# A change to a kernel

A Trainium2 kernel in raw Bass. Each change is traced through the code before it is run; then its result is given, and at the end why.

## The inputs

From the reference program:

~~~python
D_MODEL = 1024
BATCH = 1
SEQ = 512
DEPTH = 2
CHUNK = 64
Q_BLOCK = 128
ROPE_THETA = 10000.0
NORM_EPS = 1e-6
A_HEADS = 4
A_QK_DIM = 64
A_V_DIM = 2 * A_QK_DIM
B_HEADS = 8
B_Q_RANK = 256
B_KV_RANK = 128
B_NOPE_DIM = 64
B_ROPE_DIM = 32
B_V_DIM = 64
C_HEADS = 16
C_HEAD_DIM = 64
C_WIDTH = C_HEADS * C_HEAD_DIM
A_Q_COLS = A_HEADS * 2 * A_QK_DIM
A_V_COLS = A_HEADS * A_V_DIM
AB_IN_SPLITS = (A_Q_COLS, A_Q_COLS, A_V_COLS, B_Q_RANK, B_KV_RANK, B_ROPE_DIM)
AB_IN_DIM = sum(AB_IN_SPLITS)
AB_OUT_DIM = A_HEADS * A_V_DIM + B_HEADS * B_V_DIM
D_FF = ((8 * D_MODEL // 3 + 255) // 256) * 256
N_EVEN = (DEPTH + 1) // 2
N_ODD = DEPTH // 2
kernel_name = "hybrid_diff_mla_stickbreak_trunk"
_drawn_inputs = setup_inputs
def setup_inputs(seed: int = 0) -> dict:
    key = jax.random.key(seed)
    keys = list(jax.random.split(key, 32))
    def dense(shape, fan_in):
        return jax.random.normal(keys.pop(), shape, jnp.float32) * fan_in ** -0.5
    def gain(shape):
        return 1.0 + 0.02 * jax.random.normal(keys.pop(), shape, jnp.float32)
    return {
        "x": jax.random.normal(keys.pop(), (BATCH, SEQ, D_MODEL), jnp.float32),
        "norm_mix": gain((DEPTH, D_MODEL)),
        "norm_ffn": gain((DEPTH, D_MODEL)),
        "ab_w_in": dense((N_EVEN, D_MODEL, AB_IN_DIM), D_MODEL),
        "a_q_norm": gain((N_EVEN, A_QK_DIM)),
        "a_k_norm": gain((N_EVEN, A_QK_DIM)),
        "a_lambda": 0.1 * jax.random.normal(keys.pop(), (N_EVEN, 4, A_QK_DIM), jnp.float32),
        "a_out_norm": gain((N_EVEN, A_V_DIM)),
        "b_q_a_norm": gain((N_EVEN, B_Q_RANK)),
        "b_w_q_b": dense((N_EVEN, B_Q_RANK, B_HEADS * (B_NOPE_DIM + B_ROPE_DIM)), B_Q_RANK),
        "b_kv_a_norm": gain((N_EVEN, B_KV_RANK)),
        "b_w_kv_b": dense((N_EVEN, B_KV_RANK, B_HEADS * (B_NOPE_DIM + B_V_DIM)), B_KV_RANK),
        "b_q_nope_norm": gain((N_EVEN, B_NOPE_DIM)),
        "b_q_rope_norm": gain((N_EVEN, B_ROPE_DIM)),
        "b_k_nope_norm": gain((N_EVEN, B_NOPE_DIM)),
        "b_k_rope_norm": gain((N_EVEN, B_ROPE_DIM)),
        "ab_w_out": dense((N_EVEN, AB_OUT_DIM, D_MODEL), AB_OUT_DIM),
        "c_w_in": dense((N_ODD, D_MODEL, 3 * C_WIDTH), D_MODEL),
        "c_w_out": dense((N_ODD, C_WIDTH, D_MODEL), C_WIDTH),
        "ffn_w_gate": dense((DEPTH, D_MODEL, D_FF), D_MODEL),
        "ffn_w_up": dense((DEPTH, D_MODEL, D_FF), D_MODEL),
        "ffn_w_down": dense((DEPTH, D_FF, D_MODEL), D_FF),
    }
def setup_inputs(seed=0):
    import zlib
    import numpy as np
    out = dict(_drawn_inputs(seed))
    spreads = {}
    factors = {'norm_ffn': 3.15,
     'a_q_norm': 4.466,
     'a_k_norm': 5.018,
     'a_out_norm': 4.832,
     'b_q_a_norm': 8.0,
     'b_kv_a_norm': 8.0,
     'b_q_nope_norm': 8.0,
     'b_q_rope_norm': 8.0,
     'b_k_nope_norm': 8.0,
     'b_k_rope_norm': 8.0}
    for name, (base, spread) in spreads.items():
        noise = np.random.default_rng([zlib.crc32(name.encode()), seed]).standard_normal(out[name].shape)
        drawn = base * np.exp(spread * noise) if base else spread * noise
        out[name] = jnp.asarray(drawn.astype(out[name].dtype))
    for name, factor in factors.items():
        out[name] = (out[name] * factor).astype(out[name].dtype)
    return out
~~~

## The kernel

This version passes the check below. Parts that the changes do not touch are left out, as marked.

~~~python
import math
import numpy as np
import concourse.bass as bass
from concourse import mybir
F32 = mybir.dt.float32
F32R = mybir.dt.float32r
ALU = mybir.AluOpType
ACT = mybir.ActivationFunctionType
AX = mybir.AxisListType.X
P = 128
D = 1024
SEQ = 512
KT = D // P
NB = SEQ // P
# ... lines 15 to 18 left out
A_HEADS, A_DIM = 4, 64
B_HEADS, B_NOPE, B_ROPE, B_V = 8, 64, 32, 64
B_QK = B_NOPE + B_ROPE
# ... lines 22 to 48 left out
V_GAIN = 0
V_AO, V_BQL, V_BKVL, V_BQ, V_BK, V_LAM = 32, 33, 35, 36, 37, 38
V_N = 42
T_M = 0
T_Y = 48
T_A = 96
Z_LAT = 144
Z_B0 = 160
Z_B1 = 208
Z_Q = 256
Z_K = 288
# ... lines 60 to 63 left out
T_E = 448
T_MX = 452
T_NM = 460
T_L = 468
# ... lines 68 to 73 left out
T_BQ = 488
T_EPS = 489
T_EQ = 490
# ... lines 77 to 91 left out
def trunk(nc, xt, w_ab, w_in, w_down, mats, masks_a, masks_c, tabs, rows, vecs, out):
    cursor = [nc.sbuf_base]
    def place(name, shape, dt, at=None):
# ... lines 95 to 101 left out
    def pair(name, shape, at=None):
# ... lines 103 to 120 left out
    (mhi, mlo), _ = pair("mixed", [P, KT, SEQ])
    qb, _ = place("qb", [P, B_HEADS, NB, B_QK], F32)
    kb, _ = place("kb", [P, B_HEADS, NB, B_NOPE], F32)
    vb0 = cursor[0]
    vb, _ = place("vb", [P, NB, B_HEADS, 2 * B_V], F32R)
# ... lines 126 to 131 left out
    tq, _ = place("tq", [P, NB, 2 * A_DIM], F32)
    tk, _ = place("tk", [P, NB, 2 * A_DIM], F32)
    tbq, _ = place("tbq", [P, NB, 2 * B_ROPE], F32)
    tbk, _ = place("tbk", [P, NB, 2 * B_ROPE], F32)
    t2, _ = place("t2", [P, 2 * NB * 2 * A_DIM], F32)
    assert cursor[0] <= nc.sbuf_usable_end, cursor[0]
    half = 4 * KT * SEQ
    q0 = phase0 + 2 * half
    assert vb0 == phase0 + 2 * half + 4 * B_HEADS * NB * (B_QK + B_NOPE)
# ... lines 141 to 147 left out
    rawt, end = place("rawt", [P, NB * 2 * (A_DIM + B_ROPE)], F32, at=q0)
    rawg, end = place("rawg", [P, 4 * (A_DIM + B_ROPE)], F32, at=end)
    rawm, end = place("rawm", [P, 2, 256 + SEQ], F32, at=end)
    assert end <= q0 + 4 * B_HEADS * NB * B_QK
# ... lines 152 to 158 left out
    qa, _ = place("qa", [P, 2, NB, 4 * A_DIM], F32, at=phase0)
    ka, _ = place("ka", [P, 2, NB, 4 * A_DIM], F32, at=phase0 + half)
    vsize = 4 * NB * 2 * P
    kb0 = q0 + 4 * B_HEADS * NB * B_QK
    vahi = [place(f"va{n}_hi", [P, NB, 2 * P], F32R, at=at)[0] for n, at in enumerate((q0, q0 + vsize))]
    valo = [place(f"va{n}_lo", [P, NB, 2 * P], F32R, at=at)[0] for n, at in enumerate((kb0, q0 + 2 * vsize))]
# ... lines 165 to 167 left out
    assert end <= bq0 + 4 * (4 * SEQ + 4 * NB * A_DIM + 4 * NB * B_ROPE)
    e1, end = place("e1", [P, TWS], F32, at=h0)
    on, end = place("on", [P, SEQ], F32, at=end)
# ... lines 171 to 202 left out
    def S(name):
        if name not in sems:
            sems[name] = nc.alloc_semaphore(name)
        return sems[name]
    def wait(eng, name, value):
        if not isinstance(value, int) or value > 0:
            eng.wait_ge(S(name), value)
    M = {n: mat[:, i, :] for i, n in enumerate(MATS)}
    def v(col, n=1, rows=P):
# ... lines 212 to 224 left out
    def load_chunk(sp, g, s, src, width, at=0):
        wait(sp, "w_lo", g - (WSLOTS - 1))
        sp.dma_start(wraw[:, s, at:at + width], src).then_inc(S(f"w_in{s}"), 16)
    def split_hi(act, g, s, use, width=W_IN, at=0):
        act.wait_ge(S(f"w_in{s}"), 16 * use)
        wait(act, "chunk_done", g - (WSLOTS - 1))
        nc.scalar.activation(whi[:, s, at:at + width], wraw[:, s, at:at + width], ACT.Copy).then_inc(S("w_hi"), 1)
    def hi_static(act, g):
        if g < N_CHUNKS:
            split_hi(act, g, slot(g), g // WSLOTS + 1, width_of(g), token_at(g))
    def hi_at(act, g0, i, step):
        split_hi(act, g0 + i * step, slot(g0), g0 // WSLOTS + 1 + i * (step // WSLOTS))
    def split_lo(pool, g, s, width, at=0):
# ... lines 238 to 263 left out
    def project_tiles(pe, g, out_bank, src_hi, src_lo, tiles):
        pe.wait_ge(S("w_lo"), g + 1)
        for kt in tiles:
# ... lines 267 to 275 left out
    m_lo = [mlo[:, k, :] for k in range(KT)]
    SUM = {n: i for i, n in enumerate(("x", "o0", "o1", "o2", "o3", "n1", "n2", "n3"))}
    ROOT = {n: i for i, n in enumerate(("lat", "b0", "b1", "q0", "k0", "k1", "q1", "o0", "o1", "o2", "o3", "n1", "n2",
# ... lines 279 to 286 left out
    def rs_mean_dve(dve, name, scale, b):
        dve.wait_ge(S("rs_sum"), SUM[name] + 1)
        nc.vector.tensor_scalar(tiny[:, T_M:T_M + NB], bank[b][:, 0:NB], scale, EPS, ALU.mult,
                                ALU.add).then_inc(S("rs_mean"), 1)
    def rs_act(act, name, n):
        r = ROOT[name]
        m, y = tiny[:, T_M:T_M + n], tiny[:, T_Y:T_Y + n]
        act.wait_ge(S("rs_mean"), r + 1)
        nc.scalar.activation(y, m, ACT.Ln).then_inc(S("rs_ln"), 1)
        act.wait_ge(S("rs_ln"), r + 1)
        nc.scalar.activation(y, y, ACT.Exp, scale=-0.5).then_inc(S("rs_exp"), 1)
    def rs_newton_dve(dve, name, n, at):
        r = ROOT[name]
        m, y, a = (tiny[:, t:t + n] for t in (T_M, T_Y, T_A))
        n_before = 2 * (r if r < ROOT["b0"] else r - len(POOL_ROOTS))
        dve.wait_ge(S("rs_exp"), r + 1)
        wait(dve, "rs_root", r)
# ... lines 304 to 307 left out
        nc.vector.scalar_tensor_tensor(tiny[:, at:at + n], a, 1.5, y, ALU.add, ALU.mult).then_inc(S("rs_root"), 1)
    POOL_ROOTS = ("b0", "b1", "q0", "k0", "k1", "q1")
    def rs_newton_pool(pool, name, n, at):
        r, i = ROOT[name], 3 * POOL_ROOTS.index(name)
        m, y, a = (tiny[:, t:t + n] for t in (T_M, T_Y, T_A))
        pool.wait_ge(S("rs_exp"), r + 1)
        pool.wait_ge(S("rs_root"), r)
        nc.gpsimd.tensor_tensor(a, m, y, ALU.mult).then_inc(S("rs_pool"), 1)
        pool.wait_ge(S("rs_pool"), i + 1)
        nc.gpsimd.tensor_tensor(a, a, y, ALU.mult).then_inc(S("rs_pool"), 1)
        pool.wait_ge(S("rs_pool"), i + 2)
        nc.gpsimd.tensor_scalar(a, a, -0.5, 1.5, ALU.mult, ALU.add).then_inc(S("rs_pool"), 1)
        pool.wait_ge(S("rs_pool"), i + 3)
        nc.gpsimd.tensor_tensor(tiny[:, at:at + n], a, y, ALU.mult).then_inc(S("rs_root"), 1)
    def rs_spread_pe(pe, name, b):
        pe.wait_ge(S("rs_root"), ROOT[name] + 1)
# ... lines 324 to 328 left out
    def norm_act(act, n, d):
        nc.scalar.activation(hhi[:, d, :], x[:, d, :], ACT.Copy,
                             scale=v(V_GAIN + KT * n + d)).then_inc(S("norm_hi"), 1)
# ... lines 332 to 338 left out
    def norm_pool(pool, n, d):
# ... lines 340 to 344 left out
        nc.gpsimd.tensor_tensor(ssum[:], sqn[:, 0, :] if d == 1 else ssum[:], sqn[:, d % 4, :],
                                ALU.add).then_inc(S("norm_sum"), 1)
    def norm_sum_dve(dve, n, d):
# ... lines 348 to 352 left out
        nc.vector.tensor_tensor(ssum[:], sqn[:, 0, :] if d == 1 else ssum[:], sqn[:, d % 4, :],
                                ALU.add).then_inc(S("norm_sum"), 1)
# ... lines 355 to 373 left out
    def out_early_pe(pe, g0, L, d, tiles):
        project_tiles(pe, g0 + d, out_bank(d), m_hi, m_lo, tiles)
# ... lines 376 to 385 left out
    def out_act(act, g0, L, n):
        for d in range(KT):
            if d < 5:
                hi_static(act, g0 + d + 3)
            act.wait_ge(S("out_x"), L * KT + d + 1)
            norm_act(act, n, d)
            if d >= 5:
                hi_static(act, g0 + d + 3)
    def out_dve(dve, g0, L, n):
        for d in range(KT):
            dve.wait_ge(S("chunk_done"), g0 + d + 1)
            nc.vector.tensor_tensor(x[:, d, :], out_bank(d), x[:, d, :],
                                    ALU.add).then_inc(S("out_x"), 1)
# ... lines 399 to 409 left out
    def ffn_pe(pe, L, n):
        g_first = (G_FFN0, G_FFN1)[L]
        for s in range(2):
            g0 = g_first + s * FFN_HALF
            def gate_up(f, j):
                for c in range(2):
# ... lines 416 to 420 left out
                    elif s:
                        pe.wait_ge(*at_net(L, "yu"[c], f + (HALF_F - 2)))
                    project(pe, g, sl, bank[2 * j + c][:], h_hi, h_lo)
            if s == 0:
                for f in range(3):
                    for c in range(2):
# ... lines 427 to 431 left out
                        elif 2 * f + c == SUM_AFTER[L] + 1:
# ... lines 433 to 465 left out
    def ffn_act(act, L, n_next):
        g_first = (G_FFN0, G_FFN1)[L]
        for s in range(2):
# ... lines 469 to 486 left out
            for d in range(KT):
# ... lines 488 to 490 left out
                hi_static(act, g0 + 2 * HALF_F + d + 3)
    def ffn_dve(dve, L, n, n_next):
        g_first = (G_FFN0, G_FFN1)[L]
        norm_rstd_dve(dve, n, 7)
        for s in range(2):
# ... lines 496 to 509 left out
            for d in range(KT):
# ... lines 511 to 514 left out
                nc.vector.tensor_tensor(x[:, d, :], b[:], x[:, d, :], ALU.add).then_inc(S("net_x"), 1)
                if s and n_next is not None:
                    norm_dve(dve, n_next, d)
    A_SCALE = A_DIM ** -0.5
# ... lines 519 to 527 left out
    def col(t, n=1):
        return tiny[:, t:t + n]
# ... lines 530 to 563 left out
    def lat_mean_dve(dve):
        dve.wait_ge(S("rs_sum"), SUM["x"] + 1)
        nc.vector.tensor_scalar(col(T_M + 3 * NB, NB), bank[4][:, 0:NB], 1.0 / D, EPS, ALU.mult,
                                ALU.add).then_inc(S("l_eps"), 1)
        dve.wait_ge(S("l_eps"), 1)
        for t, scale in ((T_E, EPS), (T_EQ, EPS / A_SCALE ** 2)):
            nc.vector.tensor_scalar(col(t, NB), col(T_M + 3 * NB, NB), scale, None, ALU.mult).then_inc(S("l_eps"), 1)
        dve.wait_ge(S("l_eps"), 3)
        dve.wait_ge(S("l_sum"), NB)
        for j in range(3):
            last = nc.vector.scalar_tensor_tensor(col(T_M + j * NB, NB), col(T_LS + j * NB, NB), 1.0 / LAT_N[j],
                                                  col(T_E, NB), ALU.mult, ALU.add)
        last.then_inc(S("rs_mean"), 1)
    def lat_scale_dve(dve):
        for i in range(NB):
            if i == 0:
                dve.wait_ge(S("rs_root"), ROOT["lat"] + 1)
# ... lines 581 to 584 left out
    def lat_scale_act(act, i):
        act.wait_ge(S("l_kr"), i + 1)
        nc.scalar.activation(latn[:, i, B_QRANK:LAT_AT[2]], bank[i][:, B_QRANK:LAT_AT[2]], ACT.Copy,
                             scale=col(Z_LAT + NB + i)).then_inc(S("l_kv"), 1)
    LAT_BANK = (4, 5, 3)
    def lat_trans_pe(pe):
        for k in range(3):
            if k == 0:
                pe.wait_ge(S("l_q"), NB)
            elif k == 2:
# ... lines 595 to 600 left out
    LAT_V = (V_BQL, V_BQL + 1, V_BKVL)
    def lat_parts(k):
        return (qlhi[:, k, :], qllo[:, k, :]) if k < 2 else (kvhi[:], kvlo[:])
    def lat_hi_act(act, k):
        act.wait_ge(S("l_tr"), k + 1)
        nc.scalar.activation(lat_parts(k)[0], bank[LAT_BANK[k]][:], ACT.Copy,
                             scale=v(LAT_V[k])).then_inc(S("l_hi"), 1)
# ... lines 608 to 612 left out
    def rope_kr_dve(dve):
# ... lines 614 to 625 left out
        nc.vector.tensor_tensor(o, o, t, ALU.add).then_inc(S("kr"), 1)
# ... lines 627 to 708 left out
    def b_mean_dve(dve, hf):
        dve.wait_ge(S("bq_sum"), NB * hf + NB)
        dve.wait_ge(S("bk_sum"), NB * hf + NB)
        dve.wait_ge(S("rs_root"), ROOT[f"b{hf}"])
        nc.vector.scalar_tensor_tensor(col(T_M, 32), col(T_BS + 48 * hf, 32), 1.0 / B_NOPE, spread(col(T_EPS), [P, 32]),
                                       ALU.mult, ALU.add)
        nc.vector.scalar_tensor_tensor(col(T_M + 32, 16), col(T_BS + 48 * hf + 32, 16), 1.0 / B_ROPE,
                                       spread(col(T_EPS), [P, 16]), ALU.mult, ALU.add).then_inc(S("rs_mean"), 1)
    def b_pair_pool(pool, pr):
        hf, h, z = pr // 2, 2 * pr, Z_B[pr // 2] + 8 * (pr % 2)
        pool.wait_ge(S("rs_root"), ROOT[f"b{hf}"] + 1)
        pool.wait_ge(S("bq_ev"), NB * hf + NB)
        pool.wait_ge(S("bk_ev"), NB * hf + NB)
        wait(pool, "b_rope", 4 * pr)
# ... lines 723 to 737 left out
        nc.gpsimd.tensor_tensor(q[:, :, :, c:B_QK], q[:, :, :, c:B_QK], t, ALU.add).then_inc(S("b_rope"), 1)
# ... lines 739 to 742 left out
    GROUPS = ("q0", "q1", "k0", "k1", "v0", "v1")
    def t_as(p):
        return T_AS if p == 0 else T_BS + 16 * (p - 1)
# ... lines 746 to 749 left out
    def pj_pe(pe, p, c, i):
# ... lines 751 to 769 left out
        elif c == 1 and i == 1:
            last.then_inc(S("pj"), 1)
    def qk_act(act, p, t):
        n = 2 * p + t
        act.wait_ge(*at_pj(p, t))
        wait(act, "pj_sum", n - 1)
# ... lines 776 to 779 left out
        return ((qa, tq), (ka, tk))[p // 2]
    def qk_sum_dve(dve, p, t):
        dve.wait_ge(S("pj_sq"), 2 * p + t + 1)
        nc.vector.reduce_sum(col(t_as(p) + 8 * t, 8), pj_sq[:, t, :].rearrange("p (j n) -> p j n", n=A_DIM),
                             AX).then_inc(S("pj_sum"), 1)
    ROPE_AT = (1, 3, 5, 6)
    def qk_rope_pool(pool, p):
        dst, tab = qk_of(p)
        s = A_DIM // 2
        o = dst[:, p % 2, :, :].rearrange("p i (j n) -> p i j n", n=A_DIM)
        u = t2[:].rearrange("p (i j n) -> p i j n", i=NB, n=A_DIM)
        def of(a, w):
            return spread(tab[:, :, a:a + w].rearrange("p i (j n) -> p i j n", j=1), [P, NB, 4, w])
        pool.wait_ge(S("pj_c"), 2 * p + 2)
        wait(pool, "pj_add", p)
        nc.gpsimd.tensor_tensor(u[:, :, :, 0:s], o[:, :, :, s:2 * s], of(A_DIM, s), ALU.mult).then_inc(S("pj_t"), 1)
        nc.gpsimd.tensor_tensor(u[:, :, :, s:2 * s], o[:, :, :, 0:s], of(A_DIM + s, s), ALU.mult).then_inc(S("pj_t"), 1)
        pool.wait_ge(S("pj_t"), 3 * p + 2)
        nc.gpsimd.tensor_tensor(o, o, of(0, A_DIM), ALU.mult).then_inc(S("pj_t"), 1)
        pool.wait_ge(S("pj_t"), 3 * p + 3)
        nc.gpsimd.tensor_tensor(o, o, u, ALU.add).then_inc(S("pj_add"), 1)
    def k_scale_pool(pool, p):
        pool.wait_ge(S("pj_add"), p + 1)
        pool.wait_ge(S("rs_root"), ROOT[GROUPS[p]] + 1)
# ... lines 804 to 817 stand in the diff
            nc.scalar.activation(vahi[p - 4][:, i, :], pj_of(i), ACT.Copy,
                                 scale=col(Z_LAT + 3 * NB + i)).then_inc(S("va_hi"), 1)
    def va_dve(dve, p, t):
        dve.wait_ge(S("va_hi"), NB * (p - 4) + 2 * t + 2)
        for i in (2 * t, 2 * t + 1):
            nc.vector.scalar_tensor_tensor(valo[p - 4][:, i, :], pj_of(i), col(Z_LAT + 3 * NB + i),
                                           vahi[p - 4][:, i, :], ALU.mult, ALU.subtract).then_inc(S("va_lo"), 1)
    PO = (0, 256, 512, 896)
    PT_AT = ((0, 0, SEQ), (SEQ, P, SEQ), (SEQ + 384 + P, P, SEQ))
    V_AT = (0, SEQ, SEQ + 384 + 256, SEQ + 384)
    def p_of(t, b):
        return t[:, PO[b]:PO[b] + SW[b]]
    def pt_trans_pe(pe):
        for c, blocks in enumerate((((0, 0), (1, 0), (2, 0), (3, 0)), ((1, 1), (2, 1), (3, 1)), ((3, 3), (2, 2), (3, 2)))):
            for n, (b, kb) in enumerate(blocks):
                at = (4 - len(blocks) + n) * P
                last = nc.tensor.transpose(bank[c][:, at:at + P], pn[:, PO[b] + kb * P:PO[b] + (kb + 1) * P], M["ident"])
            last.then_inc(S("h_t"), 1)
    def pt_parts(t, c):
        at, lo, hi = PT_AT[c]
        return t[:, at:at + hi - lo], bank[c][:, lo:hi]
    def b_score_of(b):
        return (bank[0][:, 0:256], bank[0][:, 256:512], bank[1][:, 0:384], bank[2][:])[b]
    def b_scores_pe(pe, u):
# ... lines 842 to 861 left out
    def b_exp_act(act, u, b):
        act.wait_ge(S("h_nm"), 3 * u + max(b, 1))
        nc.scalar.activation(p_of(pn, b), b_score_of(b), ACT.Exp, bias=col(T_NM + b), scale=1.0,
# ... lines 865 to 869 left out
    def b_probs_act(act, u, c):
        b, n = B_MAX[c]
        act.wait_ge(S("h_r"), 3 * u + c + 1)
        for j in range(b, b + n):
            nc.scalar.activation(p_of(pn, j), p_of(pn, j), ACT.Copy, scale=col(T_R + j)).then_inc(S("h_p"), 1)
    def b_ptrans_pe(pe, u):
        pe.wait_ge(S("h_p"), NB * u + NB)
        pt_trans_pe(pe)
    def b_pt_act(act, u, c):
        act.wait_ge(S("h_t"), 3 * u + c + 1)
        hi, src = pt_parts(pthi, c)
        nc.scalar.activation(hi, src, ACT.Copy).then_inc(S("h_phi"), 1)
    def b_pt_dve(dve, u, c):
        dve.wait_ge(S("h_phi"), 3 * u + c + 1)
        hi, src = pt_parts(pthi, c)
        nc.vector.tensor_tensor(pt_parts(ptlo, c)[0], src, hi, ALU.subtract).then_inc(S("h_plo"), 1)
    def b_values_pe(pe, u, kb):
        pe.wait_ge(S("h_plo"), 3 * u + min(kb + 1, 3))
        if kb == 0:
            wait(pe, "b_add", u)
        for n, (rows, t) in enumerate(((P, pthi), (B_V, ptlo))):
            last = nc.tensor.matmul(bank[OUT][0:rows, TQ[kb]:SEQ], vb[:, kb, u, 0:rows],
                                    t[:, V_AT[kb]:V_AT[kb] + TW[kb]], start=(kb == 0 and n == 0),
                                    stop=(kb == NB - 1), skip_group_check=True)
        if kb == NB - 1:
            last.then_inc(S("h_o"), 1)
    def b_rows(u):
# ... lines 897 to 904 stand in the diff
        r = b_rows(u)
        nc.vector.tensor_tensor(bo[r, :], bank[OUT][0:B_V, :], bo[r, :], ALU.add).then_inc(S("b_add"), 1)
    def b_mhi_act(act, u):
        act.wait_ge(S("b_add"), u + 1)
        r = b_rows(u)
        nc.scalar.activation(mhi[r, A_HEADS + u // 2, :], bo[r, :], ACT.Copy).then_inc(S("h_mhi"), 1)
    def b_mlo_dve(dve, u):
        dve.wait_ge(S("h_mhi"), u + 1)
        r = b_rows(u)
        nc.vector.tensor_tensor(mlo[r, A_HEADS + u // 2, :], bo[r, :], mhi[r, A_HEADS + u // 2, :],
                                ALU.subtract).then_inc(S("h_mlo"), 1)
    def b_qk_pe(pe, u):
        pe.wait_ge(S("b_qk"), u // 2 + 1)
        pe.wait_ge(S("b_nope"), 2 * (u // 2) + 2)
        if u:
            pe.wait_ge(S("h_qlo"), u)
        else:
            pe.wait_ge(S("bv_lo"), 2 * NB)
        for i in range(NB):
            last = nc.tensor.transpose(bank[TRQ][0:B_QK, i * P:(i + 1) * P], qb[:, u, i, :], M["ident"])
        last.then_inc(S("h_qt"), 1)
        if u:
            pe.wait_ge(S("h_klo"), u)
        else:
# ... lines 929 to 932 left out
    def b_qk_act(act, u):
        act.wait_ge(S("h_qt"), u + 1)
        nc.scalar.activation(bqhi[0:B_QK, :], bank[TRQ][0:B_QK, :], ACT.Copy,
                             scale=tiny[0:B_QK, T_BQ:T_BQ + 1]).then_inc(S("h_qhi"), 1)
        act.wait_ge(S("h_kt"), u + 1)
        nc.scalar.activation(bkhi[0:B_NOPE, :], bank[TRK][0:B_NOPE, :], ACT.Copy,
                             scale=v(V_BK, rows=B_NOPE)).then_inc(S("h_khi"), 1)
# ... lines 940 to 947 left out
    def at_a(what, value):
        return S("h_" + what), value + B_HEADS * OF_B.get(what, 1)
# ... lines 950 to 953 left out
    def a_scores_pe(pe, u, b):
        if b == 0:
            pe.wait_ge(*at_a("qlo", 2 * u + 2))
            pe.wait_ge(*at_a("klo", u + 1))
            if u == 0:
                pe.wait_ge(S("a_zero"), 4)
                pe.wait_ge(S("h_plo"), 3 * B_HEADS)
            else:
                pe.wait_ge(*at_a("plo", 3 * u))
# ... lines 963 to 965 left out
        for j in range(2):
            if b == 3:
                pe.wait_ge(*at_a("e", 8 * u + 2 * j + 2))
# ... lines 969 to 976 left out
    def zq(u, b, j=0, n=1):
        return col(Z_Q + 16 * (u // 2) + 4 * b + 2 * (u % 2) + j, n)
    def a_max_dve(dve, u, b):
        if b < 2:
            dve.wait_ge(*at_a("s", 5 * u + b + 1))
            nc.vector.reduce_max(col(T_MX + 2 * b, 2), bank[b][:].rearrange("p (j n) -> p j n", j=2),
                                 AX).then_inc(S("h_mx"), 1)
        else:
            for j in range(2):
                dve.wait_ge(*at_a("s", 5 * u + 3 + (j + 1 if b == 3 else 0)))
                last = nc.vector.reduce_max(col(T_MX + 2 * b + j), a_score_of(b, j), AX)
            last.then_inc(S("h_mx"), 1)
        dve.wait_ge(*at_a("mx", NB * u + b + 1))
        if b == 0 and u % 2 == 0:
            dve.wait_ge(S("rs_root"), ROOT[GROUPS[u // 2]] + 1)
        nc.vector.scalar_tensor_tensor(col(T_NM + 2 * b, 2), col(T_MX + 2 * b, 2), -1.0, zq(u, b, 0, 2), ALU.mult,
                                       ALU.mult).then_inc(S("h_nm"), 1)
    def a_exp_act(act, u, b):
        act.wait_ge(*at_a("nm", NB * u + b + 1))
        for j in range(2):
            nc.scalar.activation(p_of((pn, e1)[j], b), a_score_of(b, j), ACT.Exp, bias=col(T_NM + 2 * b + j),
                                 scale=zq(u, b, j), accum_out=col(T_L + 2 * b + j)).then_inc(S("h_e"), 1)
    def a_probs_dve(dve, u, c):
        b, n = B_MAX[c]
        l = col(T_L + 2 * b, 2 * n).rearrange("p (b j) -> p b j", j=2)
        dve.wait_ge(*at_a("e", 8 * u + 2 * (b + n)))
        nc.vector.reciprocal(col(T_R + b, n), l[:, :, 1]).then_inc(S("h_r"), 1)
        dve.wait_ge(*at_a("r", 3 * u + c + 1))
# ... lines 1005 to 1007 left out
        for k in range(b, b + n):
            nc.vector.scalar_tensor_tensor(p_of(pn, k), p_of(e1, k), col(T_RHO + k), p_of(pn, k), ALU.mult,
                                           ALU.add).then_inc(S("h_p"), 1)
    def a_l0_act(act, u):
        act.wait_ge(*at_a("e", 8 * u + 8))
        nc.scalar.activation(col(T_L0, NB), tiny[:, T_L:T_L + 8:2], ACT.Square, scale=EPS ** 0.5).then_inc(S("a_l0"), 1)
    def a_ptrans_pe(pe, u):
        pe.wait_ge(*at_a("p", NB * u + NB))
        pt_trans_pe(pe)
    def a_pt_act(act, u, c):
        act.wait_ge(*at_a("t", 3 * u + c + 1))
        hi, src = pt_parts(pthi, c)
        nc.scalar.activation(hi, src, ACT.Copy).then_inc(S("h_phi"), 1)
    def a_pt_dve(dve, u, c):
        dve.wait_ge(*at_a("phi", 3 * u + c + 1))
        hi, src = pt_parts(pthi, c)
        nc.vector.tensor_tensor(pt_parts(ptlo, c)[0], src, hi, ALU.subtract).then_inc(S("h_plo"), 1)
    def a_values_pe(pe, u, kb):
        pe.wait_ge(*at_a("plo", 3 * u + min(kb + 1, 3)))
        if kb == 0:
            if u == 0:
                pe.wait_ge(S("b_add"), B_HEADS)
# ... lines 1030 to 1038 left out
    def a_qk_pe(pe, u):
        pe.wait_ge(S("pj_add"), 4)
        if u == 0:
            pe.wait_ge(S("h_qlo"), B_HEADS)
            pe.wait_ge(S("h_klo"), B_HEADS)
        else:
            pe.wait_ge(*at_a("qlo", 2 * u))
            pe.wait_ge(*at_a("klo", u))
            wait(pe, "a_on", u - 1)
        for i in range(NB):
            last = nc.tensor.transpose(bank[TRQ][:, i * P:(i + 1) * P], qa[:, u // 2, i, P * (u % 2):P * (u % 2) + P], M["ident"])
        last.then_inc(S("h_qt"), 1)
        pe.wait_ge(S("pj_k"), u // 2 + 1)
        for i in range(NB):
            last = nc.tensor.transpose(bank[TRK][:, i * P:(i + 1) * P], ka[:, u // 2, i, P * (u % 2):P * (u % 2) + P], M["ident"])
        last.then_inc(S("h_kt"), 1)
    def a_qk_act(act, u):
        act.wait_ge(*at_a("qt", u + 1))
        for j in range(2):
            r = slice(64 * j, 64 * j + 64)
            nc.scalar.activation(aqhi[r, j, :], bank[TRQ][r, :], ACT.Copy).then_inc(S("h_qhi"), 1)
        act.wait_ge(*at_a("kt", u + 1))
        nc.scalar.activation(akhi[:], bank[TRK][:], ACT.Copy).then_inc(S("h_khi"), 1)
    def a_qk_dve(dve, u):
        for j in range(2):
            dve.wait_ge(*at_a("qhi", 2 * u + j + 1))
            r = slice(64 * j, 64 * j + 64)
            nc.vector.tensor_tensor(aqlo[r, j, :], bank[TRQ][r, :], aqhi[r, j, :], ALU.subtract).then_inc(S("h_qlo"), 1)
        dve.wait_ge(*at_a("khi", u + 1))
        nc.vector.tensor_tensor(aklo[:], bank[TRK][:], akhi[:], ALU.subtract).then_inc(S("h_klo"), 1)
    def a_zero_pool(pool):
# ... lines 1070 to 1075 stand in the diff
            nc.gpsimd.memset(t[0:64, 1, :].bitcast(F32), 0.0).then_inc(S("a_zero"), 1)
            pool.wait_ge(S("a_zero"), 2 * n + 2)
    def a_osq_act(act, u):
        act.wait_ge(*at_a("o", u + 1))
        nc.scalar.activation(osq[:], bank[OUT][:], ACT.Square).then_inc(S("a_osq"), 1)
        if u:
            act.wait_ge(*at_a("mlo", u))
        nc.scalar.activation(on[:], bank[OUT][:], ACT.Copy, scale=col(T_OG)).then_inc(S("a_og"), 1)
    def a_osum_pe(pe, u):
        pe.wait_ge(S("a_osq"), u + 1)
        if u < A_HEADS - 1:
            pe.wait_ge(*at_a("klo", u + 2))
        rs_sum_pe([(osq, P)], M["ones"][:, 0:1], 1, TRK)
    def a_omean_dve(dve, u):
        dve.wait_ge(S("rs_sum"), SUM[f"o{u}"] + 1)
        dve.wait_ge(S("a_l0"), u + 1)
        dve.wait_ge(S("rs_root"), ROOT[f"o{u}"])
        nc.vector.scalar_tensor_tensor(col(T_M, NB), bank[TRK][:, 0:NB], 1.0 / (2 * A_DIM), col(T_L0, NB), ALU.mult,
                                       ALU.add).then_inc(S("rs_mean"), 1)
    def a_ospread_pe(pe, u):
        if u < A_HEADS - 1:
            pe.wait_ge(*at_a("qlo", 2 * u + 4))
        rs_spread_pe(pe, f"o{u}", TRQ)
    def a_on_dve(dve, u):
# ... lines 1100 to 1105 left out
    def a_mlo_dve(dve, u):
        dve.wait_ge(*at_a("mhi", u + 1))
        nc.vector.tensor_tensor(mlo[:, u, :], on[:], mhi[:, u, :], ALU.subtract).then_inc(S("h_mlo"), 1)
    def out_step_pe(g, e, b, k, first, start, stop):
        w = slice((4 * e + k) * P, (4 * e + k + 1) * P)
        nc.tensor.matmul(b, whi[:, slot(g), w], mhi[:, first + k, :], start=start, stop=False)
        nc.tensor.matmul(b, whi[:, slot(g), w], mlo[:, first + k, :], start=False, stop=False)
        return nc.tensor.matmul(b, wlo[:, slot(g), w], mhi[:, first + k, :], start=False, stop=stop)
    def ob_pe(pe, u, e, tiles=range(4)):
        g = G_OB + u
        if tiles[0] == 0:
            pe.wait_ge(S("w_lo"), g + 1)
            if u == 0 and e == 0:
                pe.wait_ge(S("h_mlo"), B_HEADS - 2)
                pe.wait_ge(S("va_lo"), 2 * NB)
            else:
                pe.wait_ge(S("ob_x"), 2 * u + e)
        if u == 0 and e == 0 and tiles[-1] == 3:
            pe.wait_ge(S("h_mlo"), B_HEADS)
        for k in tiles:
            last = out_step_pe(g, e, bank[7][:], k, A_HEADS, k == 0, k == 3)
        if tiles[-1] == 3:
            last.then_inc(S("chunk_done" if e else "ob"), 1)
    def ob_dve(dve, u, e):
        d = 2 * u + e
        if e:
            dve.wait_ge(S("chunk_done"), G_OB + u + 1)
        else:
            dve.wait_ge(S("ob"), u + 1)
        nc.vector.tensor_tensor(x[:, d, :], bank[7][:], x[:, d, :], ALU.add).then_inc(S("ob_x"), 1)
    OA_BANK = (6, 7, 2, OUT)
    def oa_pe(pe, d, tiles):
        g, e, b = G_OA + d // 2, d % 2, bank[OA_BANK[d % 4]][:]
        if tiles[0] == 0:
            pe.wait_ge(S("w_lo"), g + 1)
# ... lines 1141 to 1153 stand in the diff
            last.then_inc(S("chunk_done" if e else "oa"), 1)
    def oa_dve(dve, d):
        if d % 2:
            dve.wait_ge(S("chunk_done"), G_OA + d // 2 + 1)
        else:
            dve.wait_ge(S("oa"), d // 2 + 1)
        nc.vector.tensor_tensor(x[:, d, :], bank[OA_BANK[d % 4]][:], x[:, d, :], ALU.add).then_inc(S("out_x"), 1)
        if d:
            norm_dve(dve, 1, d - 1)
        if d == KT - 1:
            norm_dve(dve, 1, d)
    def oa_act(act, d):
        act.wait_ge(S("out_x"), d + 1)
        norm_act(act, 1, d)
        if d % 2:
            hi_static(act, G_OA + 3 + d // 2)
    ZB = ((0, 1, 2), (3, 4, 5))
    CP, CO = 6, 7
    ZAT = ((0, 0), (1, 0), (2, 0), (2, 256))
    BW = (512, 384, 512)
    BO = (0, 512, 896)
    def c_proj_bank(u, c):
        return bank[(CP, ZB[0][0], ZB[1][0])[c]] if is_first(u) else bank[CP]
    def c_proj_pe(pe, u, t, n=None):
        c = "qkv".index(t)
# ... lines 1179 to 1199 left out
    def c_chain_act(act, u, j, b):
# ... lines 1201 to 1205 left out
        nc.scalar.activation(a, a, ACT.Exp, scale=-1.0).then_inc(S(f"c_ex{j}"), 1)
        act.wait_ge(S(f"c_ex{j}"), n)
        nc.scalar.activation(a, a, ACT.Ln, bias=1.0).then_inc(S(f"c_ln{j}"), 1)
    def c_chain_dve(dve, u, j, b):
# ... lines 1210 to 1213 left out
        nc.vector.scalar_tensor_tensor(cs[:, r], z, 0.0, ca[j][:, r], ALU.max, ALU.add).then_inc(S(f"c_sp{j}"), 1)
# ... lines 1215 to 1271 left out
    def c_y_dve(dve, u, t):
        c = "qkv".index(t)
# ... lines 1274 to 1319 left out
    with nc.Block() as block:
# ... lines 1321 to 1370 left out
        def _(pool):
# ... lines 1372 to 1382 left out
                split_lo(pool, g, slot(g), width_of(g), token_at(g))
            def table(dst, at, gain_at, n):
                nc.gpsimd.tensor_tensor(dst[:], rawt[:, at:at + NB * n].rearrange("p (i n) -> p i n", i=NB),
                                        spread(rawg[:, gain_at:gain_at + n].rearrange("p (i n) -> p i n", i=1),
                                               [P, NB, n]), ALU.mult).then_inc(S("tabs"), 1)
            for g in range(5):
                lo(g)
            pool.wait_ge(S("tabs_in"), 16)
            pool.wait_ge(S("rows_in"), 16)
            table(tbk, NB * 2 * A_DIM, 4 * A_DIM + 2 * B_ROPE, 2 * B_ROPE)
            lo(5)
            table(tq, 0, 0, 2 * A_DIM)
            table(tk, 0, 2 * A_DIM, 2 * A_DIM)
            table(tbq, NB * 2 * A_DIM, 4 * A_DIM, 2 * B_ROPE)
            for g in range(6, 10):
                lo(g)
            lo(10)
            rs_newton_pool(pool, "b0", 48, Z_B[0])
            lo(11)
            b_pair_pool(pool, 0)
            rs_newton_pool(pool, "b1", 48, Z_B[1])
            lo(12)
            lo(13)
            for u in range(B_HEADS):
# ... lines 1407 to 1424 stand in the diff
            for d in range(KT):
                norm_pool(pool, 1, d)
                if d % 2:
                    lo(G_OA + 3 + d // 2)
            for L, g_first in ((0, G_FFN0), (1, G_FFN1)):
                run(g_first + 3, 2 * HALF_F - 3, W_IN)
                run(g_first + 2 * HALF_F, KT, W_DOWN)
                run(g_first + FFN_HALF, 2 * HALF_F, W_IN)
                gd = g_first + FFN_HALF + 2 * HALF_F
                run(gd, 3, W_DOWN)
                for d in range(KT):
                    if L == 0:
                        norm_pool(pool, 2, d)
                    if gd + d + 3 < N_CHUNKS:
                        split_lo(pool, gd + d + 3, slot(gd + d + 3), width_of(gd + d + 3))
                if L == 0:
                    run(G_C + 3, 3 * C_PAIRS - 3, W_IN)
                    run(G_OUT1, 3, W_IN)
                    for d in range(KT):
                        norm_pool(pool, 3, d)
                        split_lo(pool, G_OUT1 + d + 3, slot(G_OUT1 + d + 3), width_of(G_OUT1 + d + 3))
        @block.scalar
        def _(act):
            act.preload_act_table_set("natural_log_exp_and_others")
            act.dma_start(vec[:], vecs[:, :]).then_inc(S("vec_in"), 16)
            act.wait_ge(S("vec_in"), 16)
            for d in range(KT):
                act.wait_ge(S(f"x_in{d}"), 16)
                norm_act(act, 0, d)
                if d % 2 == 0:
                    hi_static(act, d // 2)
            hi_static(act, 4)
            for i in range(NB):
                lat_sq_act(act, i)
            hi_static(act, 5)
# ... lines 1460 to 1464 left out
            hi_static(act, 6)
            for k in range(3):
                lat_hi_act(act, k)
            hi_static(act, 7)
            for t in range(2):
                qk_act(act, 0, t)
            hi_static(act, 8)
            for what, i in B_ORDER:
                (bq_act, bkv_act)[what](act, 0, i)
                if (what, i) == (0, 3):
                    hi_static(act, 9)
            kr_hi_act(act)
            for what, i in B_ORDER:
                (bq_act, bkv_act)[what](act, 1, i)
                if (what, i) == (0, 1):
                    rs_act(act, "b0", 48)
                    hi_static(act, 10)
                if (what, i) == (0, 3):
                    hi_static(act, 11)
            rs_act(act, "b1", 48)
            hi_static(act, 12)
            b_qk_act(act, 0)
            for t in range(2):
                qk_act(act, 1, t)
            hi_static(act, 13)
            for u in range(B_HEADS):
                if u:
                    b_lower_act(act, u - 1)
                b_exp_act(act, u, 0)
                b_exp_act(act, u, 1)
                b_exp_act(act, u, 2)
                b_exp_act(act, u, 3)
                for c in range(3):
                    b_probs_act(act, u, c)
                if u in (1, 3, 5, 6):
                    rs_act(act, {1: "q0", 3: "k0", 5: "k1", 6: "q1"}[u], 16)
                if u < B_HEADS - 1:
                    b_qk_act(act, u + 1)
                else:
                    a_qk_act(act, 0)
                for c in range(3):
# ... lines 1506 to 1513 stand in the diff
                if u in (5, 7):
                    va_act(act, 2 + u // 2, 0)
                    va_act(act, 2 + u // 2, 1)
            b_lower_act(act, B_HEADS - 1)
            b_mhi_act(act, B_HEADS - 2)
            for u in range(A_HEADS):
                if u:
                    a_osq_act(act, u - 1)
                a_exp_act(act, u, 0)
                if u:
                    rs_act(act, f"o{u - 1}", NB)
# ... lines 1525 to 1531 stand in the diff
                    a_mhi_act(act, u - 1)
                a_l0_act(act, u)
                if u < A_HEADS - 1:
                    a_qk_act(act, u + 1)
                for c in range(3):
                    a_pt_act(act, u, c)
                hi_static(act, 22 + u)
            hi_static(act, 26)
            a_osq_act(act, A_HEADS - 1)
            rs_act(act, f"o{A_HEADS - 1}", NB)
            a_mhi_act(act, A_HEADS - 1)
            for d in range(KT):
                oa_act(act, d)
            rs_act(act, "n1", NB)
            ffn_act(act, 0, 2)
            act.preload_act_table_set("natural_log_exp_and_others")
            rs_act(act, "n2", NB)
            def c_act(u, nxt, hi, late=None):
                if u is not None:
                    for b in range(3):
                        c_chain_act(act, u, 0, b)
                    if not is_first(u):
                        c_lower_act(u - 1, 1)
# ... lines 1555 to 1599 left out
            c_act(None, 0, lambda c: hi_static(act, G_C + 3 + c))
            c_act(0, 1, lambda c: hi_static(act, G_C + 6 + c), lambda c: hi_static(act, G_C + 3 + c))
# ... lines 1602 to 1608 left out
        def _(dve):
# ... lines 1610 to 1634 left out
            nc.vector.tensor_scalar(tiny[:, T_NLAM:T_NLAM + 1], tiny[:, T_LD:T_LD + 1], -LAM0, None,
                                    ALU.add).then_inc(S("lam"), 1)
# ... lines 1637 to 1644 left out
            for t in range(2):
                qk_sum_dve(dve, 0, t)
            for what, i in B_ORDER:
                (bq_dve, bkv_dve)[what](dve, 0, i)
                if (what, i) == (0, 1):
                    rope_kr_dve(dve)
            b_mean_dve(dve, 0)
            for what, i in B_ORDER:
                (bq_dve, bkv_dve)[what](dve, 1, i)
                if (what, i) == (0, 1):
                    kr_lo_dve(dve)
            b_mean_dve(dve, 1)
            nc.vector.memset(pthi[:, SEQ + 384:SEQ + 384 + P].bitcast(F32), 0.0)
            nc.vector.memset(ptlo[:, SEQ + 384:SEQ + 384 + P].bitcast(F32), 0.0)
            b_qk_dve(dve, 0)
            for t in range(2):
                qk_sum_dve(dve, 1, t)
            for u in range(B_HEADS):
                b_max_dve(dve, u, 0)
                if u:
                    b_add_dve(dve, u - 1)
                b_max_dve(dve, u, 1)
                b_max_dve(dve, u, 2)
# ... lines 1668 to 1683 stand in the diff
                if u in (5, 7):
                    va_dve(dve, 2 + u // 2, 0)
                    va_dve(dve, 2 + u // 2, 1)
            for u in range(A_HEADS):
                a_max_dve(dve, u, 0)
                a_max_dve(dve, u, 1)
                if u == 0:
                    b_add_dve(dve, B_HEADS - 1)
                    b_mlo_dve(dve, B_HEADS - 2)
                if u:
                    a_omean_dve(dve, u - 1)
                a_max_dve(dve, u, 2)
                if u:
                    rs_newton_dve(dve, f"o{u - 1}", NB, Z_O)
                if u == 0:
                    b_mlo_dve(dve, B_HEADS - 1)
                a_max_dve(dve, u, 3)
                a_probs_dve(dve, u, 0)
                a_probs_dve(dve, u, 1)
                if u:
                    a_on_dve(dve, u - 1)
                a_probs_dve(dve, u, 2)
                if u:
                    a_mlo_dve(dve, u - 1)
                ob_dve(dve, u, 0)
                if u < A_HEADS - 1:
# ... lines 1710 to 1713 left out
            u = A_HEADS - 1
# ... lines 1715 to 1727 left out
            def c_out(u, j):
                dve.wait_ge(S("c_lower"), u * 2 + (j + 1))
                r = slice(C_DIM * j, C_DIM * (j + 1))
                nc.vector.tensor_tensor(co[r, :], bank[CO][0:C_DIM, :], co[r, :], ALU.add).then_inc(S("c_out"), 1)
            def c_out_lo(u, j):
                dve.wait_ge(S("c_mhi"), u * 2 + (j + 1))
                r = slice(C_DIM * j, C_DIM * (j + 1))
                nc.vector.tensor_tensor(tile_at(mlo, u, r), as3(co[r, :], u), tile_at(mhi, u, r),
# ... lines 1736 to 1785 left out
        def _(pe):
# ... lines 1787 to 1817 left out
            for u in range(B_HEADS):
                p, c = 2 + u // 2, u % 2
                b_scores_pe(pe, u)
                if u < B_HEADS - 1:
                    b_qk_pe(pe, u + 1)
                else:
                    a_qk_pe(pe, 0)
                pj_pe(pe, p, c, 0)
                pj_pe(pe, p, c, 1)
                pj_pe(pe, p, c, 2)
                b_ptrans_pe(pe, u)
                pj_pe(pe, p, c, 3)
                for kb in range(NB):
                    b_values_pe(pe, u, kb)
            for u in range(A_HEADS):
                a_scores_pe(pe, u, 0)
                a_scores_pe(pe, u, 1)
                if u:
                    a_osum_pe(pe, u - 1)
                a_scores_pe(pe, u, 2)
                if u == 0:
                    ob_pe(pe, u, 0, range(3))
                a_scores_pe(pe, u, 3)
                if u:
                    a_ospread_pe(pe, u - 1)
# ... lines 1843 to 1854 stand in the diff
            oa_pe(pe, 2, range(u))
            oa_pe(pe, 3, range(u))
            for d in range(4):
                oa_pe(pe, d, (u,))
            for d in range(4, KT):
                oa_pe(pe, d, range(A_HEADS))
            ffn_pe(pe, 0, 1)
            def c_pe(u, nxt):
                if u is not None:
                    c_scores_pe(pe, u, 0)
                    if is_first(u):
                        pe.wait_ge(S("c_vy"), 1)
                    c_scores_pe(pe, u, 1)
                if u is None:
                    pe.wait_ge(*at_net(0, "x", KT + 7))
                if nxt is not None:
                    c_proj_pe(pe, nxt, "q", need_h(pe, 2) if u is None else None)
                if u is not None:
                    if nxt is None:
                        pe.wait_ge(S("c_vy"), C_PAIRS)
                        out_early_pe(pe, G_OUT1, 1, 0, range(KT - 2))
                    c_tail_pe(pe, u, 0)
                    c_vt_pe(pe, u)
                    if nxt is None:
# ... lines 1879 to 1904 left out
def constants():
# ... lines 1906 to 1928 left out
    tabs = np.concatenate([table(A_DIM // 2), table(B_ROPE // 2)], axis=1)
    return mats, masks_a, masks_c, tabs
def layout(i):
    f = np.float32
    a = {k: np.asarray(t) for k, t in i.items()}
    def chunks(w, tiles=None):
# ... lines 1935 to 1945 left out
    wkv = a["b_w_kv_b"][0].reshape(B_KVRANK, B_HEADS, B_NOPE + B_V)
# ... lines 1947 to 1974 left out
    gains_row = np.broadcast_to(np.concatenate(grow)[None, :], (P, 4 * (A_DIM + B_ROPE)))
# ... lines 1976 to 1983 left out
    vecs[:A_DIM, V_LAM:V_LAM + 4] = a["a_lambda"][0].T
# ... lines 1985 to 2000 left out
~~~

## The check

Each version is built for the chip and then run in the instruction-level simulator with its race detector on. The run must end, and the outputs must be finite and agree with the reference within bounds. A version can fail by a data race, a semaphore race, a deadlock, NaN or inf, wrong values, a read of memory that it has not written, or a refusal by the build. The simulator fills memory that was never written with NaN and refuses most reads of bytes that still belong to an earlier tile.

## Change 1, to the kernel above

~~~diff
--- before.py
+++ after.py
@@ -804,14 +804,18 @@
         o = ka[:, p - 2, :, :].rearrange("p i (j n) -> p (i j) n", n=A_DIM)
         z = col(Z_K + 16 * (p - 2), 16).rearrange("p (n o) -> p n o", o=1)
         nc.gpsimd.tensor_tensor(o, o, spread(z, [P, 16, A_DIM]), ALU.mult).then_inc(S("pj_k"), 1)
-    def qk_mean_dve(dve, p):
-        dve.wait_ge(S("pj_sum"), 2 * p + 2)
-        dve.wait_ge(S("rs_root"), ROOT[GROUPS[p]])
-        e, n = ((T_EQ, A_DIM * A_SCALE ** 2), (T_E, A_DIM))[p // 2]
+    MEAN_AT = (("q0", 0), ("k0", 2), ("k1", 3), ("q1", 1))
+    def qk_mean_pool(pool, n):
+        name, p = MEAN_AT[n]
+        pool.wait_ge(S("pj_sum"), 2 * p + 2)
+        pool.wait_ge(S("rs_root"), ROOT[name])
+        e, scale = ((T_EQ, A_DIM * A_SCALE ** 2), (T_E, A_DIM))[p // 2]
         e = spread(col(e, NB).rearrange("p (i o) -> p i o", o=1), [P, NB, 4])
-        nc.vector.scalar_tensor_tensor(col(T_M, 16).rearrange("p (i j) -> p i j", i=NB),
-                                       col(t_as(p), 16).rearrange("p (i j) -> p i j", i=NB), 1.0 / n, e, ALU.mult,
-                                       ALU.add).then_inc(S("rs_mean"), 1)
+        m = col(T_M, 16)
+        nc.gpsimd.tensor_scalar(m, col(t_as(p), 16), 1.0 / scale, None, ALU.mult).then_inc(S("pj_m"), 1)
+        pool.wait_ge(S("pj_m"), n + 1)
+        m = m.rearrange("p (i j) -> p i j", i=NB)
+        nc.gpsimd.tensor_tensor(m, m, e, ALU.add).then_inc(S("rs_mean"), 1)
     def va_act(act, p, t):
         act.wait_ge(*at_pj(p, t))
         for i in (2 * t, 2 * t + 1):
@@ -897,8 +901,7 @@
         return slice(64 * (u % 2), 64 * (u % 2) + 64)
     def b_lower_act(act, u):
         act.wait_ge(S("h_o"), u + 1)
-        if u >= 2:
-            act.wait_ge(S("h_mlo"), u - 1)
+        wait(act, "h_mlo", u - 1)
         nc.scalar.activation(bo[b_rows(u), :], bank[OUT][B_V:P, :], ACT.Copy).then_inc(S("b_lower"), 1)
     def b_add_dve(dve, u):
         dve.wait_ge(S("b_lower"), u + 1)
@@ -1070,6 +1073,7 @@
         pool.wait_ge(S("h_s"), 3 * B_HEADS)
         pool.wait_ge(S("pj_add"), 4)
         pool.wait_ge(S("w_lo"), 14 + B_HEADS - 1)
+        pool.wait_ge(S("rs_root"), ROOT["q1"] + 1)
         for n, t in enumerate((aqhi, aqlo)):
             nc.gpsimd.memset(t[64:128, 0, :].bitcast(F32), 0.0).then_inc(S("a_zero"), 1)
             pool.wait_ge(S("a_zero"), 2 * n + 1)
@@ -1141,13 +1145,14 @@
             if d >= 4:
                 pe.wait_ge(S("out_x"), d - 3)
             elif d == 0:
-                pe.wait_ge(*at_a("mlo", A_HEADS - 1))
+                pe.wait_ge(*at_a("mlo", 2))
+                pe.wait_ge(*at_a("e", 8 * A_HEADS - 2))
             elif d == 1:
                 pe.wait_ge(S("ob_x"), KT)
             elif d == 3:
                 pe.wait_ge(S("a_og"), A_HEADS)
-        if tiles[-1] == A_HEADS - 1:
-            pe.wait_ge(*at_a("mlo", A_HEADS))
+        if tiles[-1] >= 2:
+            pe.wait_ge(*at_a("mlo", tiles[-1] + 1))
         for k in tiles:
             last = out_step_pe(g, e, b, k, 0, k == 0, k == A_HEADS - 1)
         if tiles[-1] == A_HEADS - 1:
@@ -1407,18 +1412,17 @@
                 if u % 2 == 0 and u < 6:
                     b_pair_pool(pool, u // 2 + 1)
                 if u in ROPE_AT:
+                    qk_mean_pool(pool, ROPE_AT.index(u))
                     qk_rope_pool(pool, ROPE_AT.index(u))
                 if u == B_HEADS - 1:
                     a_zero_pool(pool)
+                    k_scale_pool(pool, 3)
                 lo(14 + u)
-                if u == 1:
-                    rs_newton_pool(pool, "q0", 16, Z_Q)
-                elif u in (3, 5):
-                    rs_newton_pool(pool, ("k0", "k1")[u // 4], 16, Z_K + 16 * (u // 4))
-                elif u == 7:
-                    rs_newton_pool(pool, "q1", 16, Z_Q + 16)
-                if u in (5, 7):
-                    k_scale_pool(pool, u // 2)
+                if u in ROPE_AT:
+                    name, z = (("q0", Z_Q), ("k0", Z_K), ("k1", Z_K + 16), ("q1", Z_Q + 16))[ROPE_AT.index(u)]
+                    rs_newton_pool(pool, name, 16, z)
+                if u == 5:
+                    k_scale_pool(pool, 2)
             for u in range(A_HEADS):
                 lo(22 + u)
             lo(26)
@@ -1506,8 +1510,7 @@
                     b_pt_act(act, u, c)
                 if 0 < u < B_HEADS - 1:
                     b_mhi_act(act, u - 1)
-                if u < B_HEADS - 1:
-                    hi_static(act, 14 + u)
+                hi_static(act, 14 + u)
                 if u in (1, 3):
                     qk_act(act, 2 + u // 2, 0)
                     qk_act(act, 2 + u // 2, 1)
@@ -1525,7 +1528,6 @@
                 a_exp_act(act, u, 1)
                 if u == 0:
                     b_mhi_act(act, B_HEADS - 1)
-                    hi_static(act, 14 + B_HEADS - 1)
                 a_exp_act(act, u, 2)
                 a_exp_act(act, u, 3)
                 if u:
@@ -1668,16 +1670,14 @@
                 b_inv_dve(dve, u, 0)
                 for c in range(1, 3):
                     b_inv_dve(dve, u, c)
-                if u >= 2:
-                    b_mlo_dve(dve, u - 2)
-                if u in (1, 3, 5, 6):
-                    qk_mean_dve(dve, {1: 0, 3: 2, 5: 3, 6: 1}[u])
                 if u < B_HEADS - 1:
                     b_qk_dve(dve, u + 1)
                 else:
                     a_qk_dve(dve, 0)
                 for c in range(3):
                     b_pt_dve(dve, u, c)
+                if 0 < u < B_HEADS - 1:
+                    b_mlo_dve(dve, u - 1)
                 if u in (1, 3):
                     qk_sum_dve(dve, 2 + u // 2, 0)
                     qk_sum_dve(dve, 2 + u // 2, 1)
@@ -1843,12 +1843,14 @@
                 ob_pe(pe, u, 0, range(3, 4) if u == 0 else range(4))
                 if u < A_HEADS - 1:
                     a_qk_pe(pe, u + 1)
+                else:
+                    oa_pe(pe, 0, range(2))
                 a_ptrans_pe(pe, u)
                 ob_pe(pe, u, 1)
                 for kb in range(NB):
                     a_values_pe(pe, u, kb)
             u = A_HEADS - 1
-            oa_pe(pe, 0, range(u))
+            oa_pe(pe, 0, (2,))
             a_osum_pe(pe, u)
             oa_pe(pe, 1, range(u))
             a_ospread_pe(pe, u)
~~~

### Trace

1. The hunks in order.
 - `qk_mean_dve` becomes `qk_mean_pool`: same T_M columns, two GpSimd instructions, new semaphore `pj_m`, `rs_mean` now incremented from GpSimd.
 - `b_lower_act`: the `if u >= 2` guard becomes `wait(...)`.
 - `a_zero_pool`: one more wait on `rs_root`.
 - `oa_pe`: d=0 waits `mlo` 2 and `e` 30; `mlo` waits follow `tiles[-1]`.
 - Pool loop: means before ropes, q1 root moved from u=7 to u=6, `k_scale_pool(3)` before `lo(21)`.
 - Act: `hi_static(21)` moves into the B loop.
 - DVE: means removed; `b_mlo_dve(u-1)` placed after `b_pt_dve`.
 - PE: `oa_pe(0, range(2))` placed inside u=3, then `(2,)` after the loop.

2. Pairing of means. `ROPE_AT = (1, 3, 5, 6)` gives n=0..3, hence (q0,p0), (k0,p2), (k1,p3), (q1,p1). Act calls `rs_act` at u=1,3,5,6 for q0, k0, k1, q1, the same sequence. The ROOT tuple starts lat, b0, b1, q0, k0, k1, q1, so r = 3, 4, 5, 6. The newton tuple gives q0 to Z_Q, k0 to Z_K, k1 to Z_K+16, q1 to Z_Q+16, as before. `POOL_ROOTS` keeps the `rs_pool` counts in that order.

3. Are the sums there? `qk_sum_dve` runs p=0, p=1 before the loop, p=2 at the end of u=1, p=3 at the end of u=3. The means wait `pj_sum` at 2, 6, 8, 4; the last increments of these come at DVE u=1 or u=3 at the latest, before Pool needs them at u=3 and u=5.

4. Is T_M safe between writers? The mean for r waits `rs_root >= r`, reached when the previous root's last multiply has finished. That root's Act reads precede its `rs_exp`, and its reads of T_M and T_Y precede the last `rs_root`. The scaled write increments `pj_m`; Pool waits n+1 = 1..4, then adds in place and increments `rs_mean`. The Trainium skill warns that consecutive Pool instructions are no barrier between its cores; here a wait stands between them. Act's `rs_mean >= r+1` is met only by that add.

5. Can two engines' `rs_mean` increments meet the wrong wait? DVE's b1 increment precedes `rs_root` 3, which the q0 mean awaits; `a_omean_dve(0)` awaits `rs_root` 7, after q1. The increments form one chain. T_E and T_EQ are written by DVE before its `l_eps >= 3` wait, and the lat root follows that, so Pool sees them through `rs_root`.

6. Operands. All are SBUF columns of `tiny`, which GpSimd may use. The `tensor_scalar` with 1.0/scale and the add with `e` spread to [P, NB, 4] give the old formula. The names `t_as`, `spread`, `col` exist already.

7. Does Act stall on Pool in a cycle? At u=1 Pool does the mean, rope 0, `lo(15)`, newton q0. Act needs only the mean before `rs_act`, then reaches `hi_static(15)`, which feeds `lo(15)`. At u=6 the mean waits `rs_root` 6, from newton k1 at Pool u=5, which follows `lo(19)` fed by Act u=5. Then `lo(20)` awaits Act's later `hi_static(20)`, and newton q1 awaits `rs_exp` already issued before it. No cycle.

8. `k_scale_pool`: p=2 at u=5 after rope p=2 (`pj_add` 3) and root k0; p=3 at u=7 after `pj_add` 4 and root k1. `a_qk_pe(0)` needs `pj_k` 1, given at u=5. The added wait `rs_root >= 7` in `a_zero_pool` is met by newton q1, already issued at u=6.

9. `b_lower_act`: `wait` skips values of 0 or less, so u=0 and u=1 skip and u=2 waits 1, as before.

10. `b_mlo_dve` now serves u-1 at u=1..6, values 0..5, the same set; 6 and 7 stay in the A loop. It waits `h_mhi >= u`; Act runs `b_mhi_act(u-1)` after its transposes at u, awaiting `b_add` u, which DVE gives early in u. `b_lower_act(u)` overwrites the rows of u-2 after `h_mlo >= u-1`, so the row reuse holds; at u=7 it needs 6, given at DVE u=6. Does writing `mlo` tiles 4..6 one step earlier hit another tile? `ka` starts at `phase0 + half` and takes 8192 bytes, tiles 0..3. Some other placements are left out, so an overlap in the upper half cannot be judged.

11. `hi_static(21)` at the end of u=7: the wait is on older chunks. The A order fixes G_OB at 20 and G_OA at 24, with pj chunks 12+u in the B loop. Even with three slots `chunk_done` must be 19, meaning chunks 0..18, finished by PE at u=6. The value of WSLOTS is left out, but a lookahead of three is what the loops use. `lo(21)` still follows in Pool.

12. `oa_pe(0, range(2))` at u=3 writes bank 6. Who used it? `a_scores` b=3 waits `e` at 8u+2 and 8u+4, so its halves reuse the places of b=0 and b=1; b=2 is the other candidate. `at_a("e", 30)` stands for 24+6 exponentials, that is b=0..2 of u=3, and their maxima come earlier through `h_nm`. Bank 7 is ob's, banks 0..2 the transposes', OUT the values'. `a_score_of` itself is left out; the waits agree with it.

13. Operands of that call: tiles k=0,1 need `mlo` 2 of A, stored at DVE u=1 and u=2. `w_lo >= 25` comes from `lo(24)`, Pool's third A trip, fed by Act at the end of u=2. Exponentials up to b=2 of u=3 need only scores PE has already issued, plus `osum(2)`, issued before; no cycle. The call with `(2,)` waits `mlo` 3, and `(3,)` waits 4.

14. Accumulation in bank 6: start at k=0, no other matmul targets the bank until k=3 stops it. The Trainium skill says `first_mm` clears only its own bank, so transposes and values in between do not disturb it. `range(3)` for d=1..3 still gets `mlo` 3 from `tiles[-1] = 2`, and d=4.. get 4. The increments of `oa` and `chunk_done` remain on the last tile.

15. Weighing: no certain fault appears. The riskiest new access is the early write into bank 6, closed by `pe.wait_ge(*at_a("e", 8 * A_HEADS - 2))`; the T_M write from GpSimd is closed by `rs_root`. The residual doubt is the left-out placements and score banks. The forecast is a pass.

Verdict before the run: it passes the check (chance of passing: 84 in 100).

### Result

The version passed the check.

## Why change 1 passed

A near version failed with a data race:

~~~text
RaceCondition: Serialization hazard (Pool instruction with Q7 core 4 writing SBUF partitions 64-79 then Pool instruction with Q7 core 0 writing SBUF partitions 64-79): the earlier instruction is Pool instruction #107 and engine Pool is only synchronized with Pool instructions through #106 when the current instruction issues; two Q7 cores both reading, or both writing, the same 16 SBUF partitions at the same time can corrupt data and hang the Pool engine (seen on trn2 hardware). Make the Pool engine wait for the earlier instruction's completion before it issues the current one.
Earlier instruction:
[cut]
~~~

From that version to this one:

~~~diff
--- before.py
+++ after.py
@@ -1074,4 +1074,5 @@
         pool.wait_ge(S("pj_add"), 4)
         pool.wait_ge(S("w_lo"), 14 + B_HEADS - 1)
+        pool.wait_ge(S("rs_root"), ROOT["q1"] + 1)
         for n, t in enumerate((aqhi, aqlo)):
             nc.gpsimd.memset(t[64:128, 0, :].bitcast(F32), 0.0).then_inc(S("a_zero"), 1)
~~~

The place most easily broken is the first memset of `a_zero_pool`, `t[64:128, 0, :]`, in Pool's u=7 trip. The Q7 cores are counted from the operand's start partition, so core 0 of that memset writes partitions 64-79. Core 4 of a Pool instruction on all 128 partitions writes the same ones. Every such instruction must therefore have completed first.

In the passing code before the change, the q1 root ran after `a_zero_pool` at u=7. The Pool work in front of the memset was then covered by `pj_add` 4 and by `w_lo` 14 + 8 - 1 = 21, which counts chunks 0 to 20. The change runs `rs_newton_pool` for q1 at u=6, after `lo(20)`, so neither wait covers its last multiply, which increments only `rs_root`. The new line `pool.wait_ge(S("rs_root"), ROOT["q1"] + 1)` waits for 7, which that multiply gives.

The near version differs by this line alone. Its message names core 4 then core 0 on partitions 64-79, with Pool synchronized through #106 and not #107. The pair is likely the last multiply and the first memset: the root's earlier steps are waited on through `rs_pool`. The rule comes from the message; the Trainium skill's GPSIMD page agrees that consecutive Pool instructions are no barrier between cores. The simulator pass settles nothing about the chip.

The trace in hindsight. The outcome was reached without the reason that matters. Step 8 recounts the new wait correctly as 7 and shows that it can be met, but it asks only about deadlock, not why the memset needs it. Step 4 applies the warning about Pool cores to the T_M pair alone, and step 15 ranks the bank 6 write as riskiest. The start partition 64 of the memset is not examined anywhere.



Steps 10, 11, 12 and 14 rest in part on left-out lines: placements in `mlo`'s upper half, `WSLOTS`, `a_score_of`, and the numbers of `OUT`, `TRQ` and `TRK`. The pass settles those doubts for the simulator's run only.

To carry over. When a GpSimd instruction is moved ahead of another whose operand starts at a different partition, check that a wait or an explicit drain covers the moved instruction's completion, because different Q7 cores may then write the same 16 partitions.
